# A change to a kernel

A Trainium2 kernel in Tile. Each change is traced through the code before it is run; then its result is given, and at the end why.

## The inputs

From the reference program:

~~~python
D_MODEL = 2048
BATCH = 1
SEQ = 256
DEPTH = 2
D_MIX = D_MODEL
DIFF_WIDTH = D_MIX // 2
DIFF_HEAD_DIM = 128
DIFF_V_DIM = 2 * DIFF_HEAD_DIM
DIFF_HEADS = DIFF_WIDTH // DIFF_V_DIM
MLA_V = 128
MLA_HEADS = (D_MIX - DIFF_WIDTH) // MLA_V
MLA_NOPE = 128
MLA_ROPE = 64
Q_LORA = D_MODEL // 4
KV_LORA = D_MODEL // 8
D_FF = 4 * D_MODEL
NUM_BUCKETS = 32
MAX_DISTANCE = 128
ROPE_THETA = 10000.0
Q_BLOCK = 128
EPS = 1e-6
DIFF_Q_COLS = DIFF_HEADS * 2 * DIFF_HEAD_DIM
DIFF_K_COLS = DIFF_HEADS * 2 * DIFF_HEAD_DIM
DIFF_V_COLS = DIFF_HEADS * DIFF_V_DIM
OFF_DQ = 0
OFF_DK = OFF_DQ + DIFF_Q_COLS
OFF_DV = OFF_DK + DIFF_K_COLS
OFF_CQ = OFF_DV + DIFF_V_COLS
OFF_CKV = OFF_CQ + Q_LORA
OFF_KR = OFF_CKV + KV_LORA
IN_COLS = OFF_KR + MLA_ROPE
kernel_name = "hybrid_diffattn_mla_encoder"
_drawn_inputs = setup_inputs
def setup_inputs(seed: int = 0) -> dict:
    key = jax.random.key(seed)
    ks = jax.random.split(key, 24)
    f32 = jnp.float32
    def nrm(k, shape, scale):
        return jax.random.normal(k, shape, f32) * scale
    x = jax.random.normal(ks[0], (BATCH, SEQ, D_MODEL), f32)
    c = jax.random.normal(ks[1], (BATCH, D_MODEL), f32)
    offset = jax.random.randint(ks[2], (BATCH,), 0, 1024, dtype=jnp.int32)
    positions = (offset[:, None] + jnp.arange(SEQ, dtype=jnp.int32)[None, :]).astype(jnp.int32)
    return {
        "x": x,
        "c": c,
        "positions": positions,
        "rel_bias_table": nrm(ks[3], (NUM_BUCKETS, DIFF_HEADS), 0.5),
        "w_ada": nrm(ks[4], (DEPTH, D_MODEL, 6 * D_MODEL), D_MODEL ** -0.5),
        "b_ada": nrm(ks[5], (DEPTH, 6 * D_MODEL), 0.02),
        "w_in": nrm(ks[6], (DEPTH, D_MODEL, IN_COLS), D_MODEL ** -0.5),
        "diff_lambda_q1": nrm(ks[7], (DEPTH, DIFF_HEAD_DIM), 0.1),
        "diff_lambda_k1": nrm(ks[8], (DEPTH, DIFF_HEAD_DIM), 0.1),
        "diff_lambda_q2": nrm(ks[9], (DEPTH, DIFF_HEAD_DIM), 0.1),
        "diff_lambda_k2": nrm(ks[10], (DEPTH, DIFF_HEAD_DIM), 0.1),
        "diff_subln_g": 1.0 + nrm(ks[11], (DEPTH, DIFF_V_DIM), 0.02),
        "q_norm_g": 1.0 + nrm(ks[12], (DEPTH, Q_LORA), 0.02),
        "w_uq": nrm(ks[13], (DEPTH, Q_LORA, MLA_HEADS * (MLA_NOPE + MLA_ROPE)), Q_LORA ** -0.5),
        "kv_norm_g": 1.0 + nrm(ks[14], (DEPTH, KV_LORA), 0.02),
        "w_ukv": nrm(ks[15], (DEPTH, KV_LORA, MLA_HEADS * (MLA_NOPE + MLA_V)), KV_LORA ** -0.5),
        "w_o": nrm(ks[16], (DEPTH, D_MIX, D_MODEL), D_MIX ** -0.5),
        "w_mlp_in": nrm(ks[17], (DEPTH, D_MODEL, D_FF), D_MODEL ** -0.5),
        "w_mlp_out": nrm(ks[18], (DEPTH, D_FF, D_MODEL), D_FF ** -0.5),
        "final_norm_g": 1.0 + nrm(ks[19], (D_MODEL,), 0.02),
    }
def setup_inputs(seed=0):
    import zlib
    import numpy as np
    out = dict(_drawn_inputs(seed))
    spreads = {}
    factors = {'diff_lambda_k1': 8.0,
     'diff_lambda_q2': 4.538,
     'diff_subln_g': 7.15,
     'q_norm_g': 8.0,
     'kv_norm_g': 8.0,
     'final_norm_g': 2.942}
    for name, (base, spread) in spreads.items():
        noise = np.random.default_rng([zlib.crc32(name.encode()), seed]).standard_normal(out[name].shape)
        drawn = base * np.exp(spread * noise) if base else spread * noise
        out[name] = __import__('jax').numpy.asarray(drawn.astype(out[name].dtype))
    for name, factor in factors.items():
        out[name] = (out[name] * factor).astype(out[name].dtype)
    return out
~~~

## The kernel

This version passes the check below. Parts that the changes do not touch are left out, as marked.

~~~python
import math
from contextlib import ExitStack, nullcontext
from types import SimpleNamespace
import numpy as np
import concourse.bass as bass
from concourse import mybir
from concourse.masks import make_identity
F32 = mybir.dt.float32
F32R = mybir.dt.float32r
I32 = mybir.dt.int32
AF = mybir.ActivationFunctionType
ALU = mybir.AluOpType
AX = mybir.AxisListType
P = 128
T = 256
TX = T + 2
D = 2048
NK = D // P
DEPTH = 2
HD = 4
HM = 8
DFF = 8192
NFB = DFF // D
EPS = 1e-6
INV_D = 1.0 / D
BUCKET_FROM = [0, 1, 2, 3, 4, 5, 6, 7, 8, 12, 16, 23, 32, 46, 64, 91, 129]
INV_FREQ = [
# ... lines 28 to 36 left out
C_DELTA = 0
C_PERM = 32
C_CB = 160
C_W2 = 168
C_FREQ = 176
C_SGN = 177
NCONST = 178
V_BADA = 0
V_SUBLN = 192
V_QG = 196
V_KVG = 204
V_LAM = 208
V_T = 216
NVEC = 248
def two_pi_parts():
    parts, rest = [], 2.0 * math.pi
    for _ in range(6):
        e = math.floor(math.log2(rest))
        q = 2.0 ** (e - 5)
        part = math.floor(rest / q) * q
        parts.append(part)
        rest -= part
    parts.append(rest)
    return parts
def consts():
    c = np.zeros((P, NCONST), np.float32)
    p = np.arange(P)
    c[p, C_DELTA + p % 32] = 1.0
    c[p, C_PERM + (p ^ 32)] = 1.0
    for g in range(8):
        for r in range(4):
# ... lines 68 to 74 left out
            else:
                c[rows, C_CB + g] = -sign * (lo + hi) / 2.0
                c[rows, C_W2 + g] = 1.0 if n < 8 else ((hi - lo) / 2.0 + 0.25) ** 2
    c[:, C_FREQ] = np.asarray(INV_FREQ, np.float32)[p % 32]
    c[:, C_SGN] = np.where(p % 64 < 32, -1.0, 1.0)
    return c
EARLY = {4: (0,), 5: (1,), 6: (2,)}
WHOLE = 6
NAHEAD = 6
NNORM = 12
RATE_A0, RATE_A3, RATE_O, RATE_A1, RATE_A2, RATE_K, RATE_M = 0.7, 1.7, 0.75, 0.5, 0.7, 0.6, 0.68
FILL = "l0|1|2|3|e|||r"
class Trunk:
    def __init__(self, ctx, tc, io):
        self.nc, self.tc, self.io = tc.nc, tc, io
        pool = lambda name, bufs, **k: ctx.enter_context(tc.tile_pool(name=name, bufs=bufs, **k))
        self.fp = pool("fp", 1)
        self.wp = pool("wp", 4)
        self.up = pool("up", 40)
        self.tp = pool("tp", 6)
        self.cp = pool("cp", 1)
        self.sp = pool("sp", 8)
        self.ap = pool("ap", 6)
        self.pp = pool("pp", 8, space=bass.MemoryType.PSUM)
        self.ada_todo, self.ada_here, self.rate, self.credit = [], [], 0.0, 0.0
        self.n = 0
        self.rt = []
        self.evict = None
    def name(self, s):
        self.n += 1
        return f"{s}_{self.n}"
    def u(self, name, dt=F32):
        return self.up.tile([P, 2, T], dt, tag="u", name=self.name(name))
    def t(self, name, dt=F32):
        return self.tp.tile([P, 2, T], dt, tag="t", name=self.name(name))
    def s(self, name, n=2):
        return self.sp.tile([P, n], F32, tag=f"s{n}", name=self.name(name))
    def bank(self, name):
        return self.pp.tile([P, 2, T], F32, tag="b", name=self.name(name))
    def weights(self, src, width=2048, after=None):
# ... lines 115 to 118 left out
        for i in range(2):
            v = raw[:, i * half : (i + 1) * half]
            hi = self.wp.tile([P, half], F32R, tag="hi", name=self.name("hi"), bufs=4)
            lo = self.wp.tile([P, half], F32R, tag="lo", name=self.name("lo"), bufs=4)
            ins = nc.scalar.activation(hi, v, AF.Copy)
            if after is not None:
                self.follow(ins, after)
            ins = nc.vector.tensor_tensor(lo, v, hi.bitcast(F32), ALU.subtract)
            out.append((hi, lo))
        self.ada_sums(ins)
        self.credit += self.rate
        while self.credit >= 1.0 and self.ada_todo:
            self.credit -= 1.0
            self.ada_load()
        return out
    def raw(self, src, width):
        raw = self.wp.tile([P, width], F32, tag="raw", name=self.name("raw"), bufs=5)
        self.nc.sync.dma_start(raw, src)
        return raw
    def parts(self, name):
        v = self.u(name, F32R)
        return v[:, 0], v[:, 1], v.rearrange("p a b -> p (a b)")
    def split(self, val, name, wide=False):
        if not wide:
            hi, lo = self.u(name + "h", F32R), self.u(name + "l", F32R)
            self.nc.scalar.activation(hi, val, AF.Copy)
            self.nc.vector.tensor_tensor(lo, val, hi.bitcast(F32), ALU.subtract)
            return [(hi[:, i], lo[:, i]) for i in range(2)]
        out = [self.parts(name) for _ in range(2)]
        for i, (hi, lo, _) in enumerate(out):
            self.nc.scalar.activation(hi, val[:, i], AF.Copy)
            self.nc.vector.tensor_tensor(lo, val[:, i], hi.bitcast(F32), ALU.subtract)
        return out
    def mac(self, ps, w, c, m, x, first, last, shared=False):
        mm = self.nc.tensor.matmul
        hi, lo = w[0][:, c : c + m], w[1][:, c : c + m]
        mm(ps, hi, x[0], start=first, stop=False, skip_group_check=shared)
        mm(ps, hi, x[1], start=False, stop=False, skip_group_check=shared)
        mm(ps, lo, x[0], start=False, stop=last, skip_group_check=shared)
    def tile_cols(self, ps, src, xs, m=P):
        nk = len(xs)
        w = self.weights(src, nk * m)
        per = nk // 2
        for k in range(nk):
            self.mac(ps, w[k // per], (k % per) * m, m, xs[k], k == 0, k == nk - 1)
    def wides(self, srcs, xs):
        mm = self.nc.tensor.matmul
        nk = len(xs)
        per = nk // 2
        pss = [self.bank("ps") for _ in srcs]
        ws = [self.weights(src, nk * P) for src in srcs]
        part = lambda w, i, k: w[k // per][i][:, (k % per) * P : (k % per) * P + P]
        for ps, w in zip(pss, ws):
            for k, (_, _, both) in enumerate(xs):
                mm(ps.rearrange("p a b -> p (a b)"), part(w, 0, k), both, start=k == 0, stop=False)
        for ps, w in zip(pss, ws):
            for k, (x, _, _) in enumerate(xs):
                mm(ps[:, 0], part(w, 1, k), x, start=False, stop=k == nk - 1)
        return pss
    def pair(self, srcs, xs):
        ps = self.bank("ps")
        for j, src in enumerate(srcs):
            self.tile_cols(ps[:, j], src, xs)
        return ps
    def open_banks(self, n):
        return [self.bank("pk") for _ in range(n)]
    def by_k(self, banks, srcs, xs, k0, nk, n=4, whole=None):
        kpb = srcs[0].shape[-1] // (n * P)
        for b, src in enumerate(srcs):
            width = kpb * n * P
            if whole:
                w = [self.wp.tile([P, n * P], F32, tag=tag, name=self.name("w"), bufs=4) for tag in ("hi", "lo")]
                for i in range(kpb):
                    self.nc.sync.dma_start(w[i], src[:, i * n * P : (i + 1) * n * P])
            else:
                w = self.weights(src, width)
            for i in range(kpb):
                k = k0 + i
                for j in range(n):
                    tile = n * b + j
                    ps, last = banks[tile // 2][:, tile % 2], k == nk - 1 and tile % 2 == 1
                    c = (i * n + j) * P
                    first = k == 0 and tile % 2 == 0
                    if whole:
                        self.nc.tensor.matmul(
                            ps, w[i][:, j * P : j * P + P], whole[i], start=first, stop=last, skip_group_check=True
                        )
                    else:
                        half = width // 2
                        self.mac(ps, w[c // half], c % half, P, xs[k], first, last, True)
    def tokens_by_k(self, pss, w, xs, first, last):
        mm = self.nc.tensor.matmul
        for k, (x, (hi, lo)) in enumerate(zip(xs, w)):
            for t in range(2):
                xh, xl = (v[:, t * P : (t + 1) * P] for v in x[:2])
                ps = pss[t].rearrange("p a b -> p (a b)")
                mm(ps, xh, hi, start=first and k == 0, stop=False)
                mm(ps, xh, lo, start=False, stop=False)
                mm(ps, xl, hi, start=False, stop=last and k == len(xs) - 1)
    def small(self, src, xs, n):
        w = self.weights(src)
        nk = len(xs)
        per = nk // 2
        for j in range(n):
            if j % 2 == 0:
                ps = self.bank("pss")
            for k in range(nk):
                self.mac(ps[:, j % 2], w[k // per], (k % per) * n * P + j * P, P, xs[k], k == 0, k == nk - 1)
            if j % 2:
                yield ps
    def copy(self, ps, name, scale=1.0):
        t = self.u(name)
        self.copied = self.nc.scalar.activation(t, ps, AF.Copy, scale=scale)
        return t
    def ada_plan(self):
        self.mod, self.macc = {}, {}
        for l in range(DEPTH):
            for g in range(6):
                self.mod[l, g] = self.cp.tile([P, NK], F32, name=f"mod{l}{g}")
                self.macc[l, g] = (self.cp if l else self.fp).tile([P, NK], F32, name=f"macc{l}{g}")
        for l in range(DEPTH):
            for gs in ((0, 1), (2,), (3, 4), (5,)):
                self.ada_todo += [(l, g, 2 * q + i) for q in range(8) for g in gs for i in range(2)]
    def ada_load(self):
        w = self.wp.tile([P, D], F32, tag="raw", name=self.name("ada"), bufs=5)
        l, g, i = self.ada_todo.pop(0)
        self.nc.sync.dma_start(w, self.io["w_ada"][l, NK * g + i])
        self.ada_here.append((w, l, g, i))
    def ada_sums(self, after=None):
        nc = self.nc
        for w, l, g, i in self.ada_here:
            acc = self.macc[l, g]
            ins = nc.vector.scalar_tensor_tensor(
                w, w, 1.0, self.cond, ALU.mult, ALU.mult, accum_out=acc[:, i : i + 1]
            )
            if after is not None:
                self.follow(ins, after)
            if i % 2:
                c = slice(i - 1, i + 1)
                v = V_BADA + 96 * l + NK * g + i
                b = self.vec[:, v - 1 : v + 1]
                if g % 3 == 1:
                    nc.vector.scalar_tensor_tensor(self.mod[l, g][:, c], acc[:, c], 1.0, b, ALU.add, ALU.add)
                else:
                    nc.vector.tensor_tensor(self.mod[l, g][:, c], acc[:, c], b, ALU.add)
        self.ada_here = []
    def ada(self, n):
        self.ada_sums()
        for _ in range(n):
            self.ada_load()
            self.ada_sums()
    def ada_need(self, l, g, i):
        if (l, g, i) in self.ada_todo:
            self.ada(self.ada_todo.index((l, g, i)) + 1)
        if any(x[1:] == (l, g, i) for x in self.ada_here):
            self.ada_sums()
    def setup(self):
        nc, io, cp = self.nc, self.io, self.cp
        self.ada_plan()
        self.cond = cp.tile([P, D], F32, name="cond")
        row = self.wp.tile([1, D], F32, tag="raw", name="c_row", bufs=5)
        nc.sync.dma_start(row, io["c"])
        self.pos = cp.tile([P, T + 8], I32, name="pos")
        nc.sync.dma_start(self.pos, io["pos"])
        self.K = cp.tile([P, NCONST], F32, name="K")
        nc.sync.dma_start(self.K, io["consts"])
        self.vec = cp.tile([P, NVEC], F32, name="vec")
        nc.sync.dma_start(self.vec, io["vec"])
        self.x = cp.tile([P, NK, T], F32, name="x")
        for q in range(4):
            nc.sync.dma_start(self.x[:, 4 * q : 4 * q + 4], io["xT"][:, 4 * q : 4 * q + 4])
        self.mean = {}
        for n in (D, 2 * P):
            self.mean[n] = cp.tile([P, P], F32, name=f"mean{n}")
            nc.gpsimd.memset(self.mean[n], 1.0 / n)
        for j in range(4):
            c = slice(512 * j, 512 * j + 512)
            ps = self.bank("pc").rearrange("p a b -> p (a b)")
            nc.tensor.matmul(ps, self.mean[D][:1], row[:, c], start=True, stop=True)
            nc.scalar.activation(self.cond[:, c], ps, AF.Silu, scale=float(D))
        self.eps = cp.tile([P, 1], F32, name="eps")
        nc.gpsimd.memset(self.eps, EPS)
        self.ident = cp.tile([P, P], F32, name="ident")
# ... lines 302 to 304 left out
        ps = self.bank("pn")[:, 0]
# ... lines 306 to 312 left out
    def fills(self):
        m = {"l": self.lambdas, "r": self.rope_setup, "e": lambda: self.bias_out(self.last)}
        m.update({str(a): lambda a=a: self.bias_part(a) for a in range(4)})
        return [(lambda w=w: [m[c]() for c in w]) for w in FILL.split("|")]
    def lambdas(self):
# ... lines 318 to 321 left out
        ps = self.bank("pl")[:, 0, :4]
        nc.tensor.matmul(ps, self.mean[D], v[:, :4], start=True, stop=True)
        nc.scalar.activation(e, ps, AF.Exp, scale=float(D))
        self.lam = self.cp.tile([P, 2], F32, name="lam")
        self.gl = self.cp.tile([P, 2, 2], F32, name="gl")
# ... lines 327 to 335 left out
    def bias_setup(self):
        nc, K, pos = self.nc, self.K, self.pos
        n = T + 8
        half = lambda s, dt=F32: self.up.tile([P, 2 * T], dt, tag="u", name=self.name(s))
# ... lines 340 to 354 left out
        self.bias = self.cp.tile([P, HD, 2, T], F32, name="bias")
        self.bt = fh, fl, lh, ll
    def distances(self, a):
# ... lines 358 to 360 left out
        for t in range(2):
            j = 2 * a + t
            d = self.tp.tile([P, T], F32, tag="t", name=self.name("rt"))
# ... lines 364 to 369 left out
    def bias_part(self, a):
        nc, K = self.nc, self.K
        lh, ll = self.bt[2:]
        half = lambda s, dt=F32: self.up.tile([P, 2 * T], dt, tag="u", name=self.name(s))
        r = self.rel.pop(a)
        ps = self.bank("pb")
        out = ps.rearrange("p a b -> p (a b)")
        order = (2, 3, 6, 7, 0, 1, 4, 5)
# ... lines 378 to 399 left out
        self.evict = a, ps
    def bias_out(self, after):
        if self.evict is None:
            return
        a, ps = self.evict
        self.evict = None
        for h in range(HD):
            ins = self.nc.scalar.activation(
                self.bias[32 * a : 32 * a + 32, h], ps[32 * h : 32 * h + 32], AF.Copy, scale=-1.0
            )
            self.follow(ins, after)
    def follow(self, ins, after):
        self.tc.add_manual_dep(
            ins.ins, after.ins.name,
            mybir.DependencyInfo(mybir.DependencyClass.NoSync, mybir.DependencyReason.DATA),
            reason="issue order",
        )
    def rope_setup(self):
        nc, K, pos = self.nc, self.K, self.pos
        tl = lambda s: self.tp.tile([P, T], F32, tag="t", name=self.name(s))
# ... lines 420 to 431 left out
        self.cos = self.cp.tile([P, T], F32, name="cos")
        self.sin = self.cp.tile([P, T], F32, name="sin")
# ... lines 434 to 440 left out
    def sumsq(self, acc, val, alone=False, scale=1.0):
        nc = self.nc
        if alone:
            for i in range(2):
                t = self.tp.tile([P, T], F32, tag="t", name=self.name("sqa"))
                nc.scalar.activation(t, val[:, i], AF.Square)
                acc.append(t)
            return acc
        if acc is None:
            t = self.u("acc")
            nc.scalar.activation(t, val, AF.Square, scale=scale)
            return [t[:, 0], t[:, 1], t]
        t = self.t("sqx")
        nc.scalar.activation(t, val, AF.Square, scale=scale)
        nc.vector.tensor_tensor(acc[2], acc[2], t, ALU.add)
        return acc
    def rstd(self, acc, n):
        nc = self.nc
        ps = self.bank("pn")[:, 0]
        acc = acc[:2] + acc[3:]
        for i, a in enumerate(acc):
            nc.tensor.matmul(ps, self.mean[n], a, start=i == 0, stop=i == len(acc) - 1)
        return self.root(ps)
    def root(self, ps):
        nc = self.nc
        r = self.cp.tile([P, T], F32, tag="rstd", name=self.name("rstd"), bufs=2)
        nc.scalar.activation(r, ps, AF.Sqrt, bias=self.eps)
        nc.vector.reciprocal(r, r)
        return r
    def ahead(self, l, sh, sc, src):
        return SimpleNamespace(l=l, sh=sh, sc=sc, src=src, parts=[], banks=None, r=None, ready=0, steps=0)
    def ahead_fill(self, st, ready=0):
        st.ready += ready
        while len(st.parts) < min(st.ready, 2 * st.steps + 6):
            self.ahead_part(st, len(st.parts))
    def ahead_part(self, st, k):
# ... lines 477 to 479 left out
        sh, sc = self.mod[st.l, st.sh], self.mod[st.l, st.sc]
        hi, lo = (self.ap.tile([P, 2, TX], F32R, tag="a", name=self.name(s)) for s in ("ah", "al"))
# ... lines 482 to 489 left out
    def ahead_step(self, st, p):
        if st.banks is None:
            st.banks = [self.bank("pa").rearrange("p a b -> p (a b)") for _ in range(NAHEAD)]
        for i, w in enumerate(self.weights(st.src[p], 2 * NAHEAD * P)):
            k = 2 * p + i
            for j, ps in enumerate(st.banks):
                self.mac(ps[:, :TX], w, j * P, P, st.parts[k], k == 0, k == NK - 1)
        st.steps += 1
        self.ahead_fill(st)
    def ahead_rest(self, st, first, acc, after, loads=0):
        h = []
        for p in range(first, 8):
            if p >= loads:
                self.rate = RATE_K
            if p == after:
                r = self.rstd(acc, D)
            self.ahead_step(st, p)
            if p >= after:
                upto = NK * (p - after + 1) // (8 - after)
                while len(h) < upto:
                    h += self.modulated(r, len(h), self.mod[st.l, st.sh], self.mod[st.l, st.sc])
        st.r = r
        return h
    def scaled(self, st, b, out):
        nc = self.nc
        c = self.s("ac")
        for i in range(2):
            ps = st.banks[b + i]
            nc.scalar.activation(c[:, i : i + 1], ps[:, T : T + 1], AF.Copy)
            nc.vector.tensor_tensor(out[:, i], ps[:, :T], st.r, ALU.mult)
        return out, c
    def modulated(self, r, k, sh, sc, whole=None):
        nc = self.nc
        t = self.t("ht")
        out = [self.parts("h") for _ in range(2)]
        for i, (hi, lo, _) in enumerate(out):
            c = slice(k + i, k + i + 1)
            nc.vector.scalar_tensor_tensor(t[:, i], self.x[:, k + i], sc[:, c], r, ALU.mult, ALU.mult)
            nc.scalar.activation(hi, t[:, i], AF.Identity, bias=sh[:, c])
            nc.vector.scalar_tensor_tensor(lo, t[:, i], sh[:, c], hi.bitcast(F32), ALU.add, ALU.subtract)
        if whole is not None:
            f = self.u("hf")
            for i in range(2):
                ins = nc.scalar.activation(f[:, i], t[:, i], AF.Identity, bias=sh[:, k + i : k + i + 1])
                whole.append(f[:, i])
            self.last = ins
        return out
    def latent(self, vals, g):
        nc = self.nc
        acc = None
        for v in vals:
            acc = self.sumsq(acc, v, scale=2.0 if len(vals) == 2 else 1.0)
        r = self.rstd(acc, D if len(vals) == 2 else 2 * P)
        out = []
        for b, v in enumerate(vals):
            t = self.t("lt")
            for i in range(2):
                k = 2 * b + i
                nc.vector.scalar_tensor_tensor(t[:, i], v[:, i], g[:, k : k + 1], r, ALU.mult, ALU.mult)
            out += self.split(t, "lat")
        return out
    def norm_then_by_k(self, l, acc, sh, sc, src, n, nwhole, fill=(), early=()):
        r = self.rstd(acc, D) if l or sh else acc
        banks = self.open_banks(2 * n)
        h = []
        for p in range(8):
            k = 2 * p
            for g in (sh, sc):
                self.ada_need(l, g, k + 1)
            whole = [] if p < nwhole else None
            h += self.modulated(r, k, self.mod[l, sh], self.mod[l, sc], whole)
            self.by_k(banks, [src[l, p, b] for b in range(2)], h, k, NK, 2 * n, whole)
            if fill:
                fill.pop(0)()
            if p in early:
                for g in (sh, sc):
                    self.ada_need(l, g, k + 3)
                early[p](h)
        return h, banks
    def layer(self, l, acc, st):
        nc, io = self.nc, self.io
# ... lines 571 to 573 left out
        def next_by_k(kqs):
            def f(h):
                if not later:
                    later.extend(self.open_banks(2))
                for kq in kqs:
                    self.by_k(later, [io["w_d"][l, kq]], h, 4 * kq, NK)
            return f
# ... lines 581 to 595 left out
        self.rate = RATE_A0 if l == 0 else RATE_A1
# ... lines 597 to 599 left out
        self.mo = []
        def keys():
            ps = self.bank("pkr")
            self.tile_cols(ps[:, 0], io["w_kr"][l], h)
            self.kr = self.rope_k(ps[:, 0])
        def col(i, out, scale):
            def f():
                if i % 2 == 0:
                    self.ps = self.bank("ps")
                self.tile_cols(self.ps[:, i % 2], io["w_t"][l, i], h)
                if i % 2:
                    out.append(self.copy(self.ps, "k", scale))
            return f
        def up_k():
            kn.extend(self.copy(ps, "kn") for ps in self.small(io["w_uk"][l], ckv, 8))
        def up_q(b):
            qn.extend(self.copy(ps, "qn", ms) for ps in self.small(io["w_uq"][l, b], cq, 4))
        def up_r():
            raw = [self.copy(ps, "qr", ms) for ps in self.small(io["w_uq"][l, 2], cq, 4)]
            qr.extend(self.rope_q(x) for x in raw)
        def up_v():
            w = self.weights(io["w_uv"][l], after=None if l else self.copied)
            for cg in range(2):
                pss = [self.bank("pv") for _ in range(2)]
                self.tokens_by_k(pss, [[z[:, 512 * cg : 512 * cg + 512] for z in y] for y in w], ckv, True, True)
                vm.append([self.copy(ps, "vm") for ps in pss])
        def val(cg, kq):
            def f():
                if kq == 0:
                    self.pv = [self.bank("pv") for _ in range(2)]
                w = self.weights(io["w_dv"][l, cg, kq])
                w = [[z[:, 512 * j : 512 * j + 512] for z in y] for y in w for j in range(2)]
                self.tokens_by_k(self.pv, w, h[4 * kq : 4 * kq + 4], kq == 0, kq == 3)
                if kq == 3:
                    v.append([self.copy(ps, "v").rearrange("p a b -> p (a b)") for ps in self.pv])
            return f
        def probs(hd):
            return lambda: a.append(self.diff_probs(l, self.diff_scores(hd, q[hd], kk[hd])))
        def turn(hd):
            return lambda: at.append(self.transposed(a[hd]))
# ... lines 640 to 663 left out
        else:
            def two(i, dst, scale):
                ps = self.wides([io["w_q"][0, i + j] for j in range(2)], h)
                dst.append(self.joined(ps, self.u("qk"), scale))
# ... lines 668 to 674 left out
                if hd == 1:
                    cq += self.latent(cqr, gq)
            keys()
            self.rate = RATE_A2
        up_k()
        probs(3)()
        up_q(0)
        turn(0)()
        up_r()
        turn(1)()
        mla[0]()
        if l == 0:
            self.rate = RATE_A3
        up_v()
        turn(2)()
# ... lines 690 to 710 left out
        av[3][1]()
        o = self.mo + o
        for kq in (2, 3):
            self.by_k(banks, [io["w_oa"][l, kq]], o, 4 * kq, NK)
        st = self.ahead(l, 3, 4, io["w_m0"][0]) if l else None
        for m in range(0, 4, 2):
            self.update(m, banks[m // 2], g)
            acc = self.sumsq(acc, self.x[:, m : m + 2])
        with self.tc.manual_schedule(engines={mybir.EngineType.PE}) if l else nullcontext():
            for m in range(4, NK, 2):
                if l == 0 and m == NK - 2:
                    self.rate = 0.0
                self.update(m, self.pair([io["w_ob"][l, m - 4 + j] for j in range(2)], o), g)
                acc = self.sumsq(acc, self.x[:, m : m + 2], l == 0 and m == NK - 2)
                if st:
                    self.ahead_fill(st, 2 if m > 4 else 6)
            self.rate = RATE_K
            if st:
                h = self.ahead_rest(st, 0, acc, 2)
                first = NAHEAD, lambda: [self.relu2(*self.scaled(st, b, self.t("sum"))) for b in range(0, NAHEAD, 2)]
            else:
                h, banks = self.norm_then_by_k(l, acc, 3, 4, io["w_n0"], 3, 0)
                first = NNORM, lambda: [self.relu2(b) for b in banks]
        self.rate = RATE_M
        with self.tc.manual_schedule(engines={mybir.EngineType.PE}):
            return self.mlp(l, h, first, self.mod[l, 5])
    def mlp(self, l, h, first, g):
        io = self.io
# ... lines 739 to 742 left out
        for fb in range(NFB):
# ... lines 744 to 751 left out
            for cols in ((0, 1), (2,), (3,)) if last else ((0, 1), (2, 3)):
# ... lines 753 to 763 left out
                for kp in range(steps):
                    w = self.weights(io["w_m2"][l, fb, cols[0] // 2, (cols[0] % 2) * 4 + kp])
                    apart = end and cols == (3,) and kp == steps - 1
                    self.rows(pss, w, hid[kp * NK // steps : (kp + 1) * NK // steps], kp == 0, kp == steps - 1, apart)
                    if end and kp and work:
                        work.pop(0)()
                    if todo and kp == 1:
                        for c in todo:
                            acc = self.turned(c, y, g, acc, nxt)
                if cols == (3,) and nxt:
                    self.rate = 0.0
                    self.ahead_step(nxt, 0)
                for c, ps in zip(cols, pss):
                    for t in range(2):
                        flat = ps[t].rearrange("p a b -> p (a b)")
                        if end:
                            self.end_tile(y[t][c], flat, c, t)
                        elif fb == 0:
                            y[t][c] = self.u("y").rearrange("p a b -> p (a b)")
                            self.nc.scalar.activation(y[t][c], flat, AF.Copy)
                        else:
                            self.nc.vector.tensor_tensor(y[t][c], flat, y[t][c], ALU.add)
        if nxt:
            acc = self.turned(3, y, g, acc, nxt)
            return self.ahead_rest(nxt, 1, acc, 2, 4), nxt
        return y, None
    def end_plan(self, y, g):
        nc = self.nc
        flat = lambda z: z.rearrange("p a b -> p (a b)")
        self.gb, self.fgb = [], []
        self.part = self.cp.tile([P, 4, 2], F32, name="part")
        def rows_of(c):
            def f():
                ps = flat(self.bank("gt"))
                for j in range(4):
                    k = 4 * c + j
                    nc.tensor.transpose(
                        ps[:, j * P : (j + 1) * P], g[:, k : k + 1].broadcast_to([P, P]), self.ident
                    )
                self.gb.append(self.flat_copy(ps, "gb"))
                self.fgb.append(flat(self.u("fgb")))
                nc.sync.dma_start(self.fgb[c], self.io["fg"][:, 512 * c : 512 * c + 512])
            return f
        def turn(c):
            def f():
                for t in range(2):
                    ps = flat(self.bank("xt"))
                    for j in range(4):
                        nc.tensor.transpose(
                            ps[:, j * P : (j + 1) * P], self.x[:, 4 * c + j, t * P : (t + 1) * P], self.ident
                        )
                    nc.vector.tensor_tensor(y[t][c], y[t][c], self.gb[c], ALU.mult)
                    nc.vector.tensor_tensor(y[t][c], ps, y[t][c], ALU.add)
            return f
        both = lambda *fs: lambda: [f() for f in fs]
        return [both(rows_of(0), rows_of(1)), both(rows_of(2), rows_of(3))] + [turn(c) for c in range(4)]
    def flat_copy(self, ps, name):
        t = self.u(name).rearrange("p a b -> p (a b)")
        self.nc.scalar.activation(t, ps, AF.Copy)
        return t
    def end_tile(self, z, ps, c, t):
        nc = self.nc
        flat = lambda v: v.rearrange("p a b -> p (a b)")
        m, sq = flat(self.t("zm")), flat(self.t("zsq"))
        nc.vector.tensor_tensor(m, ps, self.gb[c], ALU.mult)
        nc.vector.tensor_tensor(z, m, z, ALU.add)
        nc.scalar.activation(sq, z, AF.Square, accum_out=self.part[:, c, t : t + 1])
        if c < 3:
            nc.vector.tensor_tensor(z, z, self.fgb[c], ALU.mult)
        if c == 2 and t == 1:
            s = self.some = self.s("psum")
            nc.vector.tensor_tensor(s, self.part[:, 0], self.part[:, 1], ALU.add)
            nc.vector.tensor_tensor(s, s, self.part[:, 2], ALU.add)
            nc.vector.tensor_scalar(s, s, INV_D, EPS, ALU.mult, ALU.add)
        if c == 3:
            r = self.s("rt", 1)
            nc.scalar.activation(r, self.part[:, 3, t : t + 1], AF.Sqrt, bias=self.some[:, t : t + 1], scale=INV_D)
            nc.vector.reciprocal(r, r)
            self.rt.append(r)
    def end(self, y):
        nc = self.nc
        for t in range(2):
            r = self.rt[t]
            for c in (3, 0, 1, 2):
                z = y[t][c]
                if c == 3:
                    nc.vector.scalar_tensor_tensor(z, z, r, self.fgb[c], ALU.mult, ALU.mult)
                elif c < 1 + t:
                    nc.vector.tensor_scalar(z, z, r, None, ALU.mult)
                else:
                    nc.scalar.activation(z, z, AF.Copy, scale=r)
                nc.sync.dma_start(self.io["out"][t * P : (t + 1) * P, 512 * c : 512 * c + 512], z)
    def rows(self, pss, w, xs, first, last, apart=False):
        n = len(pss)
        per = len(xs) // 2
        steps = [(k, (t,)) for t in range(2) for k in range(len(xs))] if apart else [(k, (0, 1)) for k in range(len(xs))]
        for k, ts in steps:
            xh, xl, _ = xs[k]
            c = (k % per) * n * 512
            hi, lo = (v[:, c : c + n * 512] for v in w[k // per])
            start, stop = first and k == 0, last and k == len(xs) - 1
            for t in ts:
                tok = slice(t * P, (t + 1) * P)
                out = [ps[t].rearrange("p a b -> p (a b)") for ps in pss]
                part = [slice(512 * j, 512 * j + 512) for j in range(n)]
                mm = self.nc.tensor.matmul
                for j, o in enumerate(out):
                    mm(o, xh[:, tok], hi[:, part[j]], start=start, stop=False)
                for j, o in enumerate(out):
                    mm(o, xh[:, tok], lo[:, part[j]], start=False, stop=False)
                for j, o in enumerate(out):
                    mm(o, xl[:, tok], hi[:, part[j]], start=False, stop=stop)
    def turned(self, c, y, g, acc, nxt=None, last=False):
        for m in range(4 * c, 4 * c + 4, 2):
            ps = self.bank("yt")
            for i in range(2):
                for t in range(2):
                    f = (m + i - 4 * c) * P
                    self.nc.tensor.transpose(ps[:, i, t * P : (t + 1) * P], y[t][c][:, f : f + P], self.ident)
            self.update(m, ps, g)
            acc = self.sumsq(acc, self.x[:, m : m + 2], last and m == NK - 2)
            if nxt:
                self.ahead_fill(nxt, 2)
        return acc
    def interleave(self, heavy, light):
        n, done = len(heavy), 0
        for i, f in enumerate(heavy):
            f()
            upto = (i + 1) * len(light) // n
            for g in light[done:upto]:
                g()
            done = upto
    def update(self, m, ps, g):
        for i in range(2):
            x = self.x[:, m + i]
            self.nc.vector.scalar_tensor_tensor(x, ps[:, i], g[:, m + i : m + i + 1], x, ALU.mult, ALU.add)
    def joined(self, ps, out, scale=1.0):
        for i in range(2):
            t = out[:, i]
            self.nc.scalar.activation(t, ps[i][:, 0], AF.Copy, scale=scale)
            if scale == 1.0:
                self.nc.vector.tensor_tensor(t, ps[i][:, 1], t, ALU.add)
            else:
                self.nc.vector.scalar_tensor_tensor(t, ps[i][:, 1], scale, t, ALU.mult, ALU.add)
        return out
    def relu2(self, ps, bias=None):
        r = self.t("relu")
        if bias is None:
            self.nc.scalar.activation(r, ps, AF.Relu)
        else:
            for i in range(2):
                self.nc.scalar.activation(r[:, i], ps[:, i], AF.Relu, bias=bias[:, i : i + 1])
        self.nc.scalar.activation(r, r, AF.Square)
        return self.split(r, "hid", True)
# ... lines 918 to 930 left out
    def rope_q(self, raw):
        nc = self.nc
        ps = self.bank("pqr")
        flat = lambda x: x.rearrange("p a b -> p (a b)")
        nc.tensor.matmul(flat(ps), self.K[:, C_PERM : C_PERM + P], flat(raw), start=True, stop=True)
        t = self.t("qrt")
        wide = lambda x: x.unsqueeze(1).broadcast_to([P, 2, T])
        nc.vector.tensor_tensor(t, ps, wide(self.sin), ALU.mult)
        nc.vector.tensor_tensor(raw, raw, wide(self.cos), ALU.mult)
        nc.vector.tensor_tensor(raw, raw, t, ALU.add)
        return raw
    def softmax_parts(self, s, least, after=None):
        nc = self.nc
        tot, r = self.s("tot"), self.s("r")
        for t in range(2):
            ins = nc.scalar.activation(
                s[:, t], s[:, t], AF.Exp, bias=least[:, t : t + 1], scale=-1.0, accum_out=tot[:, t : t + 1]
            )
            if after is not None:
                self.follow(ins, after)
        nc.vector.reciprocal(r, tot)
        return r
    def diff_scores(self, hd, q, k):
# ... lines 954 to 964 left out
        return out
    def diff_probs(self, l, scores, after=None):
        nc = self.nc
        ps_ = [s for s, _ in scores]
        rs = [self.softmax_parts(s, mx, after) for s, mx in scores]
        c1 = self.s("c1")
        nc.vector.tensor_scalar(c1, rs[1], self.lam[:, l : l + 1], None, ALU.mult)
        a = self.u("a")
        for t in range(2):
            nc.vector.tensor_scalar(ps_[1][:, t], ps_[1][:, t], c1[:, t : t + 1], None, ALU.mult)
            nc.vector.scalar_tensor_tensor(a[:, t], ps_[0][:, t], rs[0][:, t : t + 1], ps_[1][:, t], ALU.mult, ALU.subtract)
        return a
    def transposed(self, a):
        pt = self.bank("pt")
        for kt in range(2):
            for t in range(2):
                self.nc.tensor.transpose(pt[:, kt, t * P : (t + 1) * P], a[:, t, kt * P : (kt + 1) * P], self.ident)
        return self.copy(pt, "aT")
    def diff_steps(self, l, hd, at, v, out):
        nc = self.nc
        st = {}
# ... lines 986 to 1002 left out
        def turn():
            o = st["o"]
            pt = self.bank("pot")
            both = [self.parts("do") for _ in range(2)]
            for d, (hi, lo, _) in enumerate(both):
                for t in range(2):
                    nc.tensor.transpose(pt[:, d, t * P : (t + 1) * P], o[:, t, d * P : (d + 1) * P], self.ident)
                g = self.gl[:, l, d : d + 1]
                nc.scalar.activation(hi, pt[:, d], AF.Copy, scale=g)
                nc.vector.scalar_tensor_tensor(lo, pt[:, d], g, hi.bitcast(F32), ALU.mult, ALU.subtract)
            out.extend(both)
        return values, turn
    def mla_steps(self, hm, qn, qr, kn, vm):
        nc = self.nc
        st = {}
        def scores():
            ps = self.bank("psm")
            s, mx = self.t("sm"), self.s("mxm")
            for t in range(2):
                c = slice(t * P, (t + 1) * P)
                nc.tensor.matmul(ps[:, t], qn[hm // 2][:, hm % 2, c], kn[hm // 2][:, hm % 2], start=True, stop=False)
                nc.tensor.matmul(ps[:, t], qr[hm // 4][:, (hm // 2) % 2, c], self.kr[:, hm % 2], start=False, stop=True)
                nc.vector.tensor_scalar(s[:, t], ps[:, t], -1.0, None, ALU.mult, ALU.min, accum_out=mx[:, t : t + 1])
            r = self.softmax_parts(s, mx)
            for t in range(2):
                nc.scalar.activation(s[:, t], s[:, t], AF.Copy, scale=r[:, t : t + 1])
            st["s"] = s
        def turn():
            st["t"] = self.transposed(st["s"])
        def values():
            if hm % 2 == 0:
                self.pom = self.bank("pom")
            for kt in range(2):
                c = (hm % 4) * P
                v = vm[hm // 4][kt].rearrange("p a b -> p (a b)")
                nc.tensor.matmul(self.pom[:, hm % 2], v[:, c : c + P], st["t"][:, kt], start=kt == 0, stop=kt == 1)
            if hm % 2:
                self.mo += self.split(self.pom, "mo")
        return scores, turn, values
    def run(self):
        nc = self.nc
        acc, st = self.setup(), None
        for l in range(DEPTH):
            acc, st = self.layer(l, acc, st)
        self.end(acc)
def _ktiles(w):
    k, n = w.shape
    return np.ascontiguousarray(w.reshape(k // P, P, n // P, P).transpose(2, 1, 0, 3)).reshape(n // P, P, k)
def _kquarters(w, c=512, per=4):
    k = w.shape[0] // P
    return np.ascontiguousarray(w.reshape(k // per, per, P, c).transpose(0, 2, 1, 3)).reshape(k // per, P, per * c)
def _second(w, last):
    first, second = np.ascontiguousarray(w[:, :1024]), w[:, 1024:]
    if last:
        second = np.concatenate([_kquarters(np.ascontiguousarray(second[:, :512])), _kquarters(np.ascontiguousarray(second[:, 512:]))])
    else:
        second = _kquarters(np.ascontiguousarray(second), 1024, 2)
    return np.stack([_kquarters(first, 1024, 2), second])
def _layout(i):
# ... lines 1062 to 1065 left out
    pos = f["positions"][0]
    order = [j + 4 * t for j in range(4) for t in range(2)]
    posq = np.tile(pos.reshape(8, 32).T, (4, 1))[:, order]
# ... lines 1069 to 1071 left out
    vec = [feat(f["b_ada"][l], 96) for l in range(2)]
# ... lines 1073 to 1102 left out
        keep["w_ob"].append(_ktiles(np.ascontiguousarray(w[:, 512:])))
# ... lines 1104 to 1114 left out
def kernel(**inputs):
# ... lines 1116 to 1119 left out
    arrays, io = {}, {}
    for name, a in _layout(inputs).items():
        arrays[f"in_{name}"] = a
        io[name] = nc.dram_tensor(f"in_{name}", a.shape, mybir.dt.from_np(a.dtype), kind="ExternalInput").ap()
    io["out"] = nc.dram_tensor("out_y", (T, D), F32, kind="ExternalOutput").ap()
# ... lines 1125 to 1129 left out
~~~

## The check

Each version is built for the chip and then run in the instruction-level simulator with its race detector on. The run must end, and the outputs must be finite and agree with the reference within bounds. A version can fail by a data race, a semaphore race, a deadlock, NaN or inf, wrong values, a read of memory that it has not written, or a refusal by the build. The simulator fills memory that was never written with NaN and refuses most reads of bytes that still belong to an earlier tile. Tile gives a tile its slot at its first write; tiles of one tag take their slots in the order in which the code first writes them, while other ready work may be reordered; a deadlock over slots is found when the kernel is built. The race detector takes semaphore waits and drains, with what follows from them, as order. Queue order serves between TensorE's matmuls and transposes, except in the row-tile case below; on another engine it does not order a compute instruction's write after an earlier compute instruction's read, whatever the distance. It also counts as data races, when nothing orders them, two engines on one PSUM bank and 32-partition quadrant, reads included; two matmuls from different row tiles of one tiling mode into one bank and quadrant; and two Pool instructions in which different Q7 cores both read or both write the same 16 partitions, the cores being counted from each operand's start partition. A wait on an engine's compute instruction covers its earlier compute instructions. Most reads of SBUF or PSUM bytes last written under another tensor's name are refused, padding included.

## Change 1, to the kernel above

~~~diff
--- before.py
+++ after.py
@@ -82,7 +82,8 @@
 WHOLE = 6
 NAHEAD = 6
 NNORM = 12
-RATE_A0, RATE_A3, RATE_O, RATE_A1, RATE_A2, RATE_K, RATE_M = 0.7, 1.7, 0.75, 0.5, 0.7, 0.6, 0.68
+LATE = 2
+RATE_A0, RATE_Q, RATE_A3, RATE_O, RATE_A1, RATE_A2, RATE_K, RATE_M = 0.7, 2.7, 1.7, 0.75, 0.5, 0.7, 0.6, 0.68
 FILL = "l0|1|2|3|e|||r"
 class Trunk:
     def __init__(self, ctx, tc, io):
@@ -100,6 +101,7 @@
         self.n = 0
         self.rt = []
         self.evict = None
+        self.held = []
     def name(self, s):
         self.n += 1
         return f"{s}_{self.n}"
@@ -125,6 +127,7 @@
                 self.follow(ins, after)
             ins = nc.vector.tensor_tensor(lo, v, hi.bitcast(F32), ALU.subtract)
             out.append((hi, lo))
+        self.lo = ins
         self.ada_sums(ins)
         self.credit += self.rate
         while self.credit >= 1.0 and self.ada_todo:
@@ -246,6 +249,8 @@
         self.ada_here.append((w, l, g, i))
     def ada_sums(self, after=None):
         nc = self.nc
+        if self.held:
+            return
         for w, l, g, i in self.ada_here:
             acc = self.macc[l, g]
             ins = nc.vector.scalar_tensor_tensor(
@@ -279,11 +284,11 @@
         row = self.wp.tile([1, D], F32, tag="raw", name="c_row", bufs=5)
         nc.sync.dma_start(row, io["c"])
         self.pos = cp.tile([P, T + 8], I32, name="pos")
-        nc.sync.dma_start(self.pos, io["pos"])
+        nc.scalar.dma_start(self.pos, io["pos"])
         self.K = cp.tile([P, NCONST], F32, name="K")
-        nc.sync.dma_start(self.K, io["consts"])
+        nc.scalar.dma_start(self.K, io["consts"])
         self.vec = cp.tile([P, NVEC], F32, name="vec")
-        nc.sync.dma_start(self.vec, io["vec"])
+        nc.scalar.dma_start(self.vec, io["vec"])
         self.x = cp.tile([P, NK, T], F32, name="x")
         for q in range(4):
             nc.sync.dma_start(self.x[:, 4 * q : 4 * q + 4], io["xT"][:, 4 * q : 4 * q + 4])
@@ -505,9 +510,13 @@
                 r = self.rstd(acc, D)
             self.ahead_step(st, p)
             if p >= after:
-                upto = NK * (p - after + 1) // (8 - after)
+                upto = 2 * (p - after + 1) if loads else NK * (p - after + 1) // (8 - after)
+                if p == 7:
+                    upto = NK
                 while len(h) < upto:
-                    h += self.modulated(r, len(h), self.mod[st.l, st.sh], self.mod[st.l, st.sc])
+                    h += self.modulated(
+                        r, len(h), self.mod[st.l, st.sh], self.mod[st.l, st.sc], after=self.lo if loads else None
+                    )
         st.r = r
         return h
     def scaled(self, st, b, out):
@@ -518,13 +527,15 @@
             nc.scalar.activation(c[:, i : i + 1], ps[:, T : T + 1], AF.Copy)
             nc.vector.tensor_tensor(out[:, i], ps[:, :T], st.r, ALU.mult)
         return out, c
-    def modulated(self, r, k, sh, sc, whole=None):
+    def modulated(self, r, k, sh, sc, whole=None, after=None):
         nc = self.nc
         t = self.t("ht")
         out = [self.parts("h") for _ in range(2)]
         for i, (hi, lo, _) in enumerate(out):
             c = slice(k + i, k + i + 1)
-            nc.vector.scalar_tensor_tensor(t[:, i], self.x[:, k + i], sc[:, c], r, ALU.mult, ALU.mult)
+            ins = nc.vector.scalar_tensor_tensor(t[:, i], self.x[:, k + i], sc[:, c], r, ALU.mult, ALU.mult)
+            if after is not None:
+                self.follow(ins, after)
             nc.scalar.activation(hi, t[:, i], AF.Identity, bias=sh[:, c])
             nc.vector.scalar_tensor_tensor(lo, t[:, i], sh[:, c], hi.bitcast(F32), ALU.add, ALU.subtract)
         if whole is not None:
@@ -556,6 +567,8 @@
             k = 2 * p
             for g in (sh, sc):
                 self.ada_need(l, g, k + 1)
+            if p == 1:
+                self.held, self.ada_here = [], self.held + self.ada_here
             whole = [] if p < nwhole else None
             h += self.modulated(r, k, self.mod[l, sh], self.mod[l, sc], whole)
             self.by_k(banks, [src[l, p, b] for b in range(2)], h, k, NK, 2 * n, whole)
@@ -678,7 +691,11 @@
             self.rate = RATE_A2
         up_k()
         probs(3)()
+        rate = self.rate
+        if l == 0:
+            self.rate = RATE_Q
         up_q(0)
+        self.rate = rate
         turn(0)()
         up_r()
         turn(1)()
@@ -720,7 +737,16 @@
             for m in range(4, NK, 2):
                 if l == 0 and m == NK - 2:
                     self.rate = 0.0
-                self.update(m, self.pair([io["w_ob"][l, m - 4 + j] for j in range(2)], o), g)
+                srcs = [io["w_ob"][l, m - 4 + j] for j in range(2)]
+                if l == 0 and m == NK - 2:
+                    self.update(m, self.pair(srcs, o), g)
+                    for _ in range(LATE):
+                        self.ada_load()
+                    self.held, self.ada_here = self.ada_here, []
+                else:
+                    pss = self.wides(srcs, o)
+                    for j in range(2):
+                        self.update(m, [ps[:, j] for ps in pss], g)
                 acc = self.sumsq(acc, self.x[:, m : m + 2], l == 0 and m == NK - 2)
                 if st:
                     self.ahead_fill(st, 2 if m > 4 else 6)
@@ -777,7 +803,7 @@
                     for t in range(2):
                         flat = ps[t].rearrange("p a b -> p (a b)")
                         if end:
-                            self.end_tile(y[t][c], flat, c, t)
+                            self.before = self.end_tile(y[t][c], flat, c, t)
                         elif fb == 0:
                             y[t][c] = self.u("y").rearrange("p a b -> p (a b)")
                             self.nc.scalar.activation(y[t][c], flat, AF.Copy)
@@ -824,12 +850,14 @@
     def end_tile(self, z, ps, c, t):
         nc = self.nc
         flat = lambda v: v.rearrange("p a b -> p (a b)")
-        m, sq = flat(self.t("zm")), flat(self.t("zsq"))
+        m, sq, zf = flat(self.t("zm")), flat(self.t("zsq")), z
+        if c == 3 and t == 0:
+            zf = self.y3 = flat(self.u("zf"))
         nc.vector.tensor_tensor(m, ps, self.gb[c], ALU.mult)
-        nc.vector.tensor_tensor(z, m, z, ALU.add)
+        last = nc.vector.tensor_tensor(z, m, z, ALU.add)
         nc.scalar.activation(sq, z, AF.Square, accum_out=self.part[:, c, t : t + 1])
-        if c < 3:
-            nc.vector.tensor_tensor(z, z, self.fgb[c], ALU.mult)
+        if c < 3 or t == 0:
+            nc.vector.tensor_tensor(zf, z, self.fgb[c], ALU.mult)
         if c == 2 and t == 1:
             s = self.some = self.s("psum")
             nc.vector.tensor_tensor(s, self.part[:, 0], self.part[:, 1], ALU.add)
@@ -840,19 +868,23 @@
             nc.scalar.activation(r, self.part[:, 3, t : t + 1], AF.Sqrt, bias=self.some[:, t : t + 1], scale=INV_D)
             nc.vector.reciprocal(r, r)
             self.rt.append(r)
+        return last
     def end(self, y):
         nc = self.nc
-        for t in range(2):
+        for t, order, act in ((0, (0, 1, 3, 2), (0, 1)), (1, (0, 2, 1, 3), (2,))):
             r = self.rt[t]
-            for c in (3, 0, 1, 2):
-                z = y[t][c]
-                if c == 3:
+            for c in order:
+                z = self.y3 if c == 3 and t == 0 else y[t][c]
+                if c in act:
+                    nc.scalar.activation(z, z, AF.Copy, scale=r)
+                elif c == 3 and t:
                     nc.vector.scalar_tensor_tensor(z, z, r, self.fgb[c], ALU.mult, ALU.mult)
-                elif c < 1 + t:
-                    nc.vector.tensor_scalar(z, z, r, None, ALU.mult)
                 else:
-                    nc.scalar.activation(z, z, AF.Copy, scale=r)
-                nc.sync.dma_start(self.io["out"][t * P : (t + 1) * P, 512 * c : 512 * c + 512], z)
+                    ins = nc.vector.tensor_scalar(z, z, r, None, ALU.mult)
+                    if t == 0:
+                        self.follow(ins, self.before)
+                q = nc.scalar if c in act and t else nc.sync
+                q.dma_start(self.io["out"][t * P : (t + 1) * P, 512 * c : 512 * c + 512], z)
     def rows(self, pss, w, xs, first, last, apart=False):
         n = len(pss)
         per = len(xs) // 2
@@ -896,7 +928,8 @@
     def update(self, m, ps, g):
         for i in range(2):
             x = self.x[:, m + i]
-            self.nc.vector.scalar_tensor_tensor(x, ps[:, i], g[:, m + i : m + i + 1], x, ALU.mult, ALU.add)
+            p = ps[i] if isinstance(ps, list) else ps[:, i]
+            self.nc.vector.scalar_tensor_tensor(x, p, g[:, m + i : m + i + 1], x, ALU.mult, ALU.add)
     def joined(self, ps, out, scale=1.0):
         for i in range(2):
             t = out[:, i]
@@ -1037,7 +1070,7 @@
                 v = vm[hm // 4][kt].rearrange("p a b -> p (a b)")
                 nc.tensor.matmul(self.pom[:, hm % 2], v[:, c : c + P], st["t"][:, kt], start=kt == 0, stop=kt == 1)
             if hm % 2:
-                self.mo += self.split(self.pom, "mo")
+                self.mo += self.split(self.pom, "mo", True)
         return scores, turn, values
     def run(self):
         nc = self.nc
~~~

### Trace

**Step 1, the hunks.**
- Constants: `LATE = 2` and `RATE_Q = 2.7` are added.
- `__init__`: `self.held = []`.
- `weights`: `self.lo = ins` keeps the last `lo` subtraction.
- `ada_sums`: returns at once while `self.held` is non-empty.
- `setup`: the `pos`, `consts` and `vec` loads move to `nc.scalar`.
- `ahead_rest`, `modulated`: slower production of `h` when `loads`, plus an optional NoSync edge on `self.lo`.
- `norm_then_by_k`: at `p == 1` the held ada tiles go back to `ada_here`.
- `layer`: `RATE_Q` around `up_q(0)`; `wides` replaces `pair` for `w_ob`, except in layer 0 at m = 14, where two ada tiles are loaded and held.
- `mlp`, `end_tile`, `end`: new tile `zf`/`y3`, new order, `self.before`, stores on two queues.
- `update`: accepts a list. `mla_steps`: `split(..., True)`.

**Step 2, setup DMAs.** ACT is a legal issuer of plain DMAs; the Trainium skill (DMA: Bandwidth & Descriptors) names SP and ACT as the HWDGE pair. Targets are unchanged, and Tile places the waits for the readers of `K`, `vec` and `pos`.

**Step 3, `split` in wide form.** Does every consumer of `mo` accept the new layout? The wide form makes two `parts` tiles, each a tuple (hi, lo, both), from `val[:, i]`. `by_k` reaches `mac`, which uses `x[0]` and `x[1]`. `wides` unpacks three items. The other half of `o` comes from `out.extend(both)` with `both = [self.parts("do") ...]`, also triples. The count of `u` tiles stays two per split. The old two-item tuples would have broken `wides`; the changed line in `mla_steps` removes that.

**Step 4, `wides` on `w_ob`.** `xs` has 16 entries, so `per = 8` and width 2048, which is the row length that `_ktiles` gives for K = 2048. The first pass writes 512 columns, hi weight times [hi | lo], with `start` at k = 0 clearing the whole bank. The second adds lo weight times hi into `ps[:, 0]`. Thus `ps[:, 0]` holds hi·hi + lo·hi and `ps[:, 1]` holds hi·lo. The caller runs `update` for j = 0 and j = 1 with `[ps[:, j] for ps in pss]`: x[m] gets bank 0's two halves, x[m+1] bank 1's. Each term is added once, scaled by the same `g` column. Each DVE instruction has one PSUM input.

Slots: two `weights` calls take four `hi` and four `lo` tiles, exactly the four buffers. The next trip's first conversions wait for this trip's matmuls, which need nothing later. PSUM: two banks per trip of eight, released by the updates; in layer 1 the six `pa` banks open only afterwards in `ahead_step`. No cycle appears under the manual PE order either.

**Step 5, the held tiles.** In layer 0 at m = 14 the rate is 0. The two `weights` calls of `pair` empty `ada_here`, and credit below 1 loads nothing. Then two `ada_load` calls fill it and it becomes `held`. While held, `ada_sums` does nothing. Question: can `modulated` at p = 0 or p = 1 read a `mod` column whose sum is held? At p = 1 the `ada_need` calls stand before the release, and the release only makes the list visible; the sums follow in `by_k`, after `modulated`. A held (0,3,≤3) or (0,4,≤3) would therefore be a read of unwritten bytes.

Position in `ada_todo`: groups 0 and 1 are indices 0 to 31, group 2 is 32 to 47, and the p = 0 and p = 1 columns of groups 3 and 4 are 48 to 55. So 56 pops are needed beforehand. The first norm forces 32. Afterwards come, at 0.7, `keys` (1) and the `col` tiles (about 6), and, after `up_v` at 1.7, `val` (2 × 4 = 8 if used as its indices suggest): some 15 calls, about 18 loads. Then `up_k` 0.7, `up_q(0)` 2.7, `up_r` 0.7, `up_v` 1.7, the other `up_q` about 1.7: about 7. Four `w_oa` calls at 0.75 or more give 3, and ten `w_ob` calls 7.5. The sum is near 70. Lines 581 to 595, 640 to 663 and 690 to 710 are left out, so this is an estimate, but it clears 56. `RATE_Q` raises it by two.

The next need, p = 2, reaches index 59; by then the held list has been released and summed in p = 1's first `weights`. The concatenation `self.held + self.ada_here` keeps the even column before the odd, so `acc[:, c]` is complete when read.

**Step 6, `raw` slots around the hold.** Five buffers. First writes: a, b held, W0, perhaps c, W1, perhaps d, W2. At 0.6 per call with credit below 1, p = 0 loads at most two. Live when W2 is needed: a, b, c, d plus W2 = 5. d takes W0's slot and W2 takes W1's; both are freed by conversions that do not depend on a to d. Then the sums follow W2's `lo`. It fits with none spare.

For `RATE_Q`: `small` calls `weights` once, credit is below 3.7, so at most three loads; W, three ada tiles and the next W make five. That also fits. `LATE` pops from a list with over a hundred entries left.

**Step 7, `ahead_rest`.** With `loads` = 4, `after` = 2: p = 2 makes h up to 2, p = 3 up to 4, p = 6 up to 10, and p = 7 is forced to `NK` = 16. So `h` is complete. `self.lo` is set by the `weights` call inside the `ahead_step` just before; the edge joins two DVE instructions. That `lo` waits on slots freed by earlier ahead matmuls, never on `h`. The `mod[1, 0]` and `mod[1, 1]` columns for k ≤ 15 are also needed by `ahead_part` (partly left out), which has built part 15 before step 7.

**Step 8, the tail.** For c = 3, t = 0, `zf` is a new `u` tile; y 8, gb 4, fgb 4 and hid 16 make 32 of 40, so a slot exists once `h` is dead. It is written by `z * fgb[3]` before `end` scales it by `rt[0]`. For c < 3, `zf` is `z`, as before. For t = 1, c = 3 the branch `elif c == 3 and t` applies both factors. Each of the eight blocks gets fgb and r exactly once and is stored once to its own slice. `self.some` is written at c = 2, t = 1, ahead of c = 3. `self.before` is the add of c = 3, t = 1, on DVE; nothing it needs comes from `end`. Stores on ACT and SP write disjoint output.

**Step 9, weighing.** The riskiest new access is the read of `mod[0, 3]` and `mod[0, 4]` at p = 0 and 1 while sums are held; the count of earlier loads closes it, supported by `self.held, self.ada_here = [], self.held + self.ada_here` before p = 2. A slip there would be G. The `raw` ring is tight but acyclic. The forecast is that the version passes, with the left-out layer lines as the remaining doubt.

Verdict before the run: it passes the check (chance of passing: 87 in 100).

### Result

The version passed the check.

## Why change 1 passed

A near version read memory that it had not written, or went out of bounds:

~~~text
RuntimeError: Attempt to read data for sbuf tensor macc04_88 (id: 15) accessed memory that's partially uninitialized
~~~

From that version to this one:

~~~diff
--- before.py
+++ after.py
@@ -250,4 +250,6 @@
     def ada_sums(self, after=None):
         nc = self.nc
+        if self.held:
+            return
         for w, l, g, i in self.ada_here:
             acc = self.macc[l, g]
@@ -567,6 +569,5 @@
                 self.ada_need(l, g, k + 1)
             if p == 1:
-                self.ada_here += self.held
-                self.held = []
+                self.held, self.ada_here = [], self.held + self.ada_here
             whole = [] if p < nwhole else None
             h += self.modulated(r, k, self.mod[l, sh], self.mod[l, sc], whole)
~~~

The easiest place to break is the pairing inside `ada_sums`. An odd `i` reads two columns, `acc[:, c]` with `c = slice(i - 1, i + 1)`, so the even column must be summed first. `ada_todo` lists each pair in order, but `LATE = 2` can stop between an even column and its partner: the even tile is held and the odd one is loaded at p = 0 by a later `weights` call.

The near version had no guard, so a `weights` call in p = 0 could sum that odd tile while its partner was held. Its `self.ada_here += self.held` also put held tiles after newer ones, the same inversion at p = 1. Its message names `macc04_88` as partially uninitialized, which fits group 4 of layer 0 with the odd column summed before the even. Which of the two routes was met is not shown; the first is likely if the partner was loaded by p = 0's first `weights` call.

Here `if self.held: return` keeps every sum back, and `[], self.held + self.ada_here` releases them oldest first. The rule comes from the code, and the message confirms it.

On a chip. No chip run of this version is shown, and a pass in the simulator leaves that open.

The trace in hindsight. The forecast was right. Step 5 decided it: it noted that `ada_sums` does nothing while tiles are held and that the concatenation keeps the even column before the odd. It did not ask what a partner loaded during p = 0 would do without the guard, and step 9 ranked the `mod` reads as riskiest instead. The recounts agree: 32 + 16 = 48, p = 0 and 1 columns at 48 to 55, p = 2 reaching 59, five `raw` slots, 32 `u` tiles, `upto` 2, 4, 10, 16. Step 5's total near 70 rests on left-out lines and a guess. The pass settles, for the simulator, that the held columns were not needed at p = 0 or 1, and, for the build, that the `raw` ring does not lock.

To carry over. When a change defers some items of an ordered list whose later step reads results of two neighbours, check that the cut may fall inside a pair, that no newer item is processed while its partner waits, and that the release puts the older items first.
